# A change to a kernel

A Trainium2 kernel in raw Bass. Each change is traced through the code before it is run; then its result is given, and at the end why.

## The inputs

From the reference program:

~~~python
D_MODEL = 2048
BATCH = 1
SEQ = 256
DEPTH = 1
N_META = 16
GRID_W = 64
ROW_WIN = 8
COL_WIN = 16
NA_HEAD_DIM = 64
NA_WIDTH = D_MODEL // 2
NA_HEADS = NA_WIDTH // NA_HEAD_DIM
SSM_WIDTH = D_MODEL // 2
SSM_GROUP = 16
SSM_GROUPS = SSM_WIDTH // SSM_GROUP
SSM_STATE = 64
DT_MIN = 1e-3
DT_MAX = 1e-1
D_FF = ((8 * D_MODEL // 3 + 255) // 256) * 256
CONV_W = 3
RMS_EPS = 1e-6
IN_SPLITS = [NA_WIDTH, 2 * NA_WIDTH, 3 * NA_WIDTH, 3 * NA_WIDTH + SSM_WIDTH,
             3 * NA_WIDTH + SSM_WIDTH + D_MODEL]
IN_COLS = 3 * NA_WIDTH + SSM_WIDTH + 2 * D_MODEL
kernel_name = "hybrid_natten_s5_convffn_encoder"
_drawn_inputs = setup_inputs
def setup_inputs(seed: int = 0) -> dict:
    key = jax.random.key(seed)
    ks = jax.random.split(key, 24)
    f32 = jnp.float32
    G, N, C = SSM_GROUPS, SSM_STATE, SSM_GROUP
    def nrm(k, shape, scale):
        return jax.random.normal(k, shape, f32) * scale
    n_idx = jnp.arange(N, dtype=f32)
    lam_re = -0.5 + 0.01 * jax.random.normal(ks[5], (DEPTH, 2, G, N), f32)
    lam_im = math.pi * n_idx + 0.01 * jax.random.normal(ks[6], (DEPTH, 2, G, N), f32)
    log_step = jax.random.uniform(ks[7], (DEPTH, 2, G), f32, math.log(DT_MIN), math.log(DT_MAX))
    b_scale = (2.0 * C) ** -0.5
    c_scale = (2.0 * N) ** -0.5
    return {
        "x": nrm(ks[0], (BATCH, SEQ, D_MODEL), 1.0),
        "meta_tokens": nrm(ks[1], (N_META, D_MODEL), 1.0),
        "norm1_g": 1.0 + nrm(ks[2], (DEPTH, D_MODEL), 0.02),
        "w_in": nrm(ks[3], (DEPTH, D_MODEL, IN_COLS), D_MODEL ** -0.5),
        "na_rpb": nrm(ks[4], (DEPTH, NA_HEADS, 2 * ROW_WIN - 1, 2 * COL_WIN - 1), 0.02),
        "ssm_lam_re": lam_re,
        "ssm_lam_im": lam_im,
        "ssm_log_step": log_step,
        "ssm_b_re": nrm(ks[8], (DEPTH, 2, G, N, C), b_scale),
        "ssm_b_im": nrm(ks[9], (DEPTH, 2, G, N, C), b_scale),
        "ssm_c_re": nrm(ks[10], (DEPTH, 2, G, C, N), c_scale),
        "ssm_c_im": nrm(ks[11], (DEPTH, 2, G, C, N), c_scale),
        "ssm_d": nrm(ks[12], (DEPTH, SSM_WIDTH), 1.0),
        "w_glu": nrm(ks[13], (DEPTH, SSM_WIDTH, SSM_WIDTH), SSM_WIDTH ** -0.5),
        "w_proj_na": nrm(ks[14], (DEPTH, NA_WIDTH, D_MODEL), NA_WIDTH ** -0.5),
        "w_proj_ssm": nrm(ks[15], (DEPTH, SSM_WIDTH, D_MODEL), SSM_WIDTH ** -0.5),
        "w_out": nrm(ks[16], (DEPTH, D_MODEL, D_MODEL), D_MODEL ** -0.5),
        "norm2_g": 1.0 + nrm(ks[17], (DEPTH, D_MODEL), 0.02),
        "w_up": nrm(ks[18], (DEPTH, D_MODEL, 2 * D_FF), D_MODEL ** -0.5),
        "conv_w": nrm(ks[19], (DEPTH, CONV_W, D_FF), CONV_W ** -0.5),
        "conv_b": nrm(ks[20], (DEPTH, D_FF), 0.01),
        "w_down": nrm(ks[21], (DEPTH, D_FF, D_MODEL), D_FF ** -0.5),
        "final_g": 1.0 + nrm(ks[22], (D_MODEL,), 0.02),
    }
def setup_inputs(seed=0):
    import zlib
    import numpy as np
    out = dict(_drawn_inputs(seed))
    spreads = {}
    factors = {'norm1_g': 8.0,
     'na_rpb': 23.808,
     'ssm_lam_re': 64.0,
     'ssm_lam_im': 27.286,
     'ssm_log_step': 25.911,
     'ssm_b_re': 39.76,
     'ssm_b_im': 39.432,
     'ssm_c_re': 39.392,
     'ssm_c_im': 39.568,
     'norm2_g': 3.647,
     'conv_b': 23.946,
     'final_g': 7.971}
    for name, (base, spread) in spreads.items():
        noise = np.random.default_rng([zlib.crc32(name.encode()), seed]).standard_normal(out[name].shape)
        drawn = base * np.exp(spread * noise) if base else spread * noise
        out[name] = __import__('jax').numpy.asarray(drawn.astype(out[name].dtype))
    for name, factor in factors.items():
        out[name] = (out[name] * factor).astype(out[name].dtype)
    return out
~~~

## The kernel

This version passes the check below. Parts that the changes do not touch are left out, as marked.

~~~python
import math
from contextlib import ExitStack
import numpy as np
import concourse.bass as bass
from concourse import mybir
D_MODEL = 2048
SEQ = 256
N_META = 16
GRID_W = 64
ROW_WIN = 8
COL_WIN = 16
DH = 64
HEADS = (D_MODEL // 2) // DH
HALF = D_MODEL // 2
GROUP = 16
GROUPS = HALF // GROUP
STATE = 64
D_FF = ((8 * D_MODEL // 3 + 255) // 256) * 256
# ... lines 19 to 21 left out
DIRS = 2
P = 128
L = N_META + SEQ
LIVE = N_META - 2
NL = L - LIVE
KT = D_MODEL // P
KH = HALF // P
FT = D_FF // P
DEPTH = 4
UNIT = 1024
CB = 256
HB = 512
UKT = UNIT // CB
X_PARTS = ((0, 2), (2, 4), (4, 8), (8, 12), (12, 16))
# ... lines 36 to 38 left out
CHUNK = 4
NCH = L // CHUNK
PAIRS = GROUPS // 2
GSLOTS = 3
WSLOTS = 2
PB = P // (2 * GROUP)
TG = P // GROUP
# ... lines 46 to 53 left out
WK = N_META + GRID_ROWS * KCOLS
NB = WK - P
KB = P // 2
KA = WK - KB
KEYS_A = (slice(0, KA), slice(KB, WK))
TWO_PI_HI = 6.28125
TWO_PI_MID = 0.0019350051879882812
# ... lines 61 to 67 stand in the diff
    ACT = mybir.ActivationFunctionType
    ALU = mybir.AluOpType
    AX = mybir.AxisListType
    ds = bass.ds
    q_d = nc.dram_tensor("q_scratch", [KH, P, SEQ], F, kind="Internal").ap()
    k_d = nc.dram_tensor("k_scratch", [KH, P, 2 * WK], F, kind="Internal").ap()
# ... lines 74 to 79 stand in the diff
        def sem(name):
            return ctx.enter_context(nc.semaphore(name))
        base = (nc.sbuf_base + 31) // 32 * 32
        cursor = [base]
        def keep(name, shape, dt=F):
            t = nc.alloc_sbuf_tensor_at(name, shape, dt, offset=cursor[0])
            cursor[0] += (int(np.prod(shape[1:])) * 4 + 31) // 32 * 32
# ... lines 87 to 101 left out
        ident = keep("ident", [P, P])
# ... lines 103 to 109 left out
        sgm = keep("half_signs", [P, 2])
        eye = keep("same_channel", [P, 2, GROUP])
        arena = (cursor[0] + 31) // 32 * 32
        def at(name, off, shape, dt=F):
            assert off % 32 == 0 and arena + off + int(np.prod(shape[1:])) * 4 <= nc.sbuf_usable_end, (name, off)
            return nc.alloc_sbuf_tensor_at(name, shape, dt, offset=arena + off)
        X = at("scan_states", 0, [P, NCH // 2, DIRS * GROUPS, 2])
        prm = at("params", 0, [P, 24, P])
        pw = at("powers", 12288, [P, CHUNK + 1, 2, P])
# ... lines 119 to 128 left out
        U2 = at("u_chunks", o_y + 8704, [P, PAIRS, NCH])
        R1 = at("b_states", 52736, [P, DIRS * GROUPS, GROUP])
        C1 = at("c_states", 60928, [P, DIRS * GROUPS, GROUP])
        C2 = at("c_swapped", 69120, [P, DIRS * GROUPS, GROUP])
        pwG1 = at("pow_out", 77312, [P, DIRS * GROUPS, CHUNK])
        pwG2 = at("pow_out_im", 79360, [P, DIRS * GROUPS, CHUNK])
        aa = at("chunk_step", 81408, [P, 2, DIRS * GROUPS])
# ... lines 136 to 147 stand in the diff
        yl = at("y_loaded", o_y, [P, KH, CHUNK, NCH])
        yT = at("y_ssm", 87744, [P, KH, L])
        anh = at("attn_hi", 44032, [P, KH, NL], R)
        anl = at("attn_lo", 44032 + 8256, [P, KH, NL], R)
        strip = nc.alloc_sbuf_tensor_at("lag_strip", [P, 2, LAGS, GROUP], F, offset=o_sq)
        qm = nc.alloc_sbuf_tensor_at("q_meta", [P, KH, 2], F, offset=o_sq + 896)
        km = nc.alloc_sbuf_tensor_at("k_meta", [P, KH, N_META], F, offset=o_sq + 960)
# ... lines 155 to 160 left out
        S = at("scores", 80128, [P, 4, WK])
# ... lines 162 to 184 left out
        ps = ctx.enter_context(nc.psum_tensor("ps", [P, 8, 512], F))
# ... lines 186 to 191 left out
        s_tab = [sem(f"state_tables_loaded_{n}") for n in "bc"]
# ... lines 193 to 216 left out
        s_u = sem("u_chunks_ready")
        s_kev = sem("qkv_block_copied")
        s_kst = [sem(f"qk_stored_{i}") for i in range(2)]
        s_vtd = sem("v_block_copied")
        s_vtp = sem("v_transposed")
# ... lines 222 to 229 stand in the diff
        s_scan = sem("scan_done")
        s_gm = sem("g_made")
        s_kps = sem("strip_summed")
        s_st = sem("strip_masked")
        s_yps = sem("y_summed")
# ... lines 235 to 328 left out
        def bias_load(eng, b):
            if b > 1:
                eng.wait_ge(s_bm, b - 1)
            eng.dma_start(bi[:, b % 2, :, :], near_bias[b]).then_inc(s_bl[b % 2], 16)
        @block.sync
        def _(sp):
            def x_load(n):
                first, last = X_PARTS[n]
                sp.dma_start(x0T[:, first:last, :], tokens[:, first:last, :]).then_inc(s_x[n], 16)
            def load(base_u, k, src):
                if isinstance(base_u, int) and base_u + k < DEPTH:
                    pass
                else:
                    sp.wait_ge(s_lo, base_u + (k - DEPTH + 1))
# ... lines 343 to 345 left out
                sp.dma_start(dst, src).then_inc(s_raw[k % DEPTH], 16)
# ... lines 347 to 360 left out
            first_load(5)
            x_load(4)
            first_load(6)
            first_load(7)
            sp.dma_start(prm[:, 0:3, :], ssm_params).then_inc(s_par, 16)
# ... lines 366 to 372 stand in the diff
                else:
                    for h in range(2):
                        sp.dma_start(swapped[64 * h:64 * h + 64, gs, :], src[64 - 64 * h:128 - 64 * h, gs, :])\
                          .then_inc(s_tab[n], 16)
            for k in range(8):
                load_in(U_U, 3 * HALF, 1, (k,))
# ... lines 379 to 386 stand in the diff
                if k == 0:
                    sp.wait_ge(s_ust, 16 * 4)
# ... lines 389 to 396 stand in the diff
                if 8 <= u < 12:
                    table_load(1, u - 8)
            for i in range(ITERS_IN):
                load_in(U_Q, 0, i)
            def y_store(t):
                sp.wait_ge(s_yge, t + 1)
                sp.dma_start(y_d[t, :, :, :, :, :].rearrange("b g j c n -> (g j c) b n"),
                             U2[:, PB * t:PB * (t + 1), :]).then_inc(s_yst[t % 2], 16)
            def y_load(t):
                sp.wait_ge(s_yst[t % 2], 16 * (t // 2 + 1))
                for j in range(CHUNK):
                    sp.dma_start(yl[:, t, j, :], y_d[t, :, :, j, :, :].rearrange("b g c n -> (b g) c n")).then_inc(s_yl, 16)
            for i in range(4):
                load_in(U_G, 4 * HALF, i)
            for t in range(KH):
# ... lines 412 to 415 left out
                if t == 2:
                    for n in range(2):
                        sp.wait_ge(s_kst[n], 16 * 8)
                        sp.wait_ge(s_vst[n], 16 * 4)
                    sp.wait_ge(s_gm, KH // 2)
# ... lines 421 to 423 left out
                elif t == 5:
                    sp.wait_ge(s_gm, KH)
# ... lines 426 to 446 left out
            with sp.Fori(0, FT // 4) as i:
                for k in range(16):
                    col = i * (2 * CB) + ((k // 8) * CB + (k % 8 // 4) * D_FF)
                    load(U_UP + 16 * i, k, kblock(w_up[0], col, k % 4))
            for half in range(2):
                with sp.Fori(0, FT // 4) as i:
                    for k in range(4):
                        src = w_down[0][ds(i * (4 * P) + k * P, P), half * UNIT:(half + 1) * UNIT]
                        load((U_DOWN + FT * half) + 4 * i, k, src)
            for h in range(2):
                sp.wait_ge(s_oc[h], 1)
                sp.dma_start(out[0, 0:P, h * HALF:(h + 1) * HALF], otok[:, 0, h * HALF:(h + 1) * HALF]).then_inc(s_out, 16)
            for c in range(2):
                for h in range(2):
                    sp.wait_ge(s_oc[h], c + 2)
                    sp.dma_start(out[0, P:SEQ, cols_of(h, c)], otok[:, 1, cols_of(h, c)]).then_inc(s_out, 16)
            sp.wait_ge(s_out, 96)
        def hi_unit(act, base_u, k):
# ... lines 465 to 467 left out
            act.activation(slot(whi, k), slot(raw, k), ACT.Copy).then_inc(s_hi, 1)
        def lo_unit(pool, base_u, k):
            pool.wait_ge(s_hi, base_u + (k + 1))
            pool.tensor_tensor(slot(wlo, k), slot(raw, k), slot(whi, k).bitcast(F), ALU.subtract).then_inc(s_lo, 1)
# ... lines 472 to 476 left out
        def _(pool):
# ... lines 478 to 515 left out
            def bias_reach(b):
# ... lines 517 to 519 left out
                for ht in range(4):
                    last = pool.tensor_tensor(
# ... lines 522 to 541 left out
        def _(act):
# ... lines 543 to 554 left out
            def x_hi(n):
                act.wait_ge(s_x[n], 16)
                for k in range(*X_PARTS[n]):
                    act.activation(hnh[:, k, :], x0T[:, k, :], ACT.Copy, scale=gains[:, k:k + 1]).then_inc(s_nh, 1)
# ... lines 559 to 602 left out
            def v_copy(i, k):
# ... lines 604 to 610 left out
                act.activation(vm[:, 4 * i + 2 * k:4 * i + 2 * k + 2, :].rearrange("p a b -> p (a b)"),
                               ps[0:N_META, b, 0:CB], ACT.Copy, scale=tsp[0:N_META, 0:1]).then_inc(s_vcp, 1)
            def v_store(i, k):
                act.wait_ge(s_vcp, 2 * i + (k + 1 + SEED))
                col = i * (2 * CB) + k * CB
                act.dma_start(v_d[:, :, col:col + CB].rearrange("h p c -> p h c"), vst[k][0:KA, 0:2, :]).then_inc(s_vst[k], 16)
                act.dma_start(o_d[:, col:col + CB], vst[k][:, 2, :]).then_inc(s_vst[k], 16)
            def v_blocks(i):
                for k in range(2):
# ... lines 620 to 624 left out
                    for h in range(2):
                        last = act.activation(window(stg[:, k, :, :], h), window_source(2 * k, h), ACT.Copy)
                    last.then_inc(s_vtd, 1)
# ... lines 628 to 630 left out
                    elif i:
                        v_copy(i - 1, 1)
                        v_store(i - 1, 1)
            for i in range(ITERS_IN):
                v_blocks(i)
            v_copy(ITERS_IN - 1, 1)
            def store_block(n):
# ... lines 638 to 657 stand in the diff
            act.wait_ge(s_pd, 1)
            for t in range(KH):
# ... lines 660 to 667 stand in the diff
                    hi_unit(act, U_K + DEPTH, 2 * t + 3)
            def q_copy(n):
                act.wait_ge(s_used, U_Q + 4 * (n + 1))
                act.wait_ge(s_kst[n % 2], 32 * (n // 2 + 2))
                banks = 2 * ((n + 1) % 2)
# ... lines 673 to 675 left out
                act.activation(qm[:, 2 * n:2 * n + 2, :], ps[:, banks:banks + 2, 0:2], ACT.Copy).then_inc(s_qev, 1)
# ... lines 677 to 679 left out
            def gate_copy(n):
                act.wait_ge(s_used, U_G + 4 * (n + 1))
                banks = 2 * ((n + 1) % 2)
                act.activation(gate_na[:, 2 * n:2 * n + 2, :], ps[:, banks:banks + 2, 0:NL], ACT.Copy).then_inc(s_ga, 1)
# ... lines 684 to 694 left out
            for t in range(KH):
                hi_unit(act, U_G + 4 * G_SCAN + DEPTH, t)
                act.wait_ge(s_yps, t + 1)
                act.activation(U2[:, PB * t:PB * (t + 1), :], ps[:, 4:4 + PB, 0:NCH], ACT.Gelu_apprx_tanh).then_inc(s_yge, 1)
            def att_exp(b):
                act.wait_ge(s_nm, b + 1 + SEED)
                for ht in range(4):
                    last = act.activation(S[:, ht, :], S[:, ht, :], ACT.Exp,
                                          bias=stat[:, 0, ht:ht + 1], accum_out=stat[:, 1, ht:ht + 1])
                last.then_inc(s_e, 1)
            def att_hi(b):
                act.wait_ge(s_pv, b + 1 + SEED)
                for t in range(2):
                    last = act.activation(by_query(anh[:, b, 2:NL])[:, t, :, :],
                                          ps[:, t, 2 * WK:2 * WK + P].rearrange("p (r c) -> p r c", c=QCOLS), ACT.Copy)
                last.then_inc(s_ah, 1)
# ... lines 711 to 713 left out
            def y_order():
# ... lines 715 to 717 left out
                act.activation(ygh[:, :, :], yT[:, :, LIVE:L], ACT.Copy).then_inc(s_ygh, 1)
# ... lines 719 to 733 left out
            act.activation(ptm[:, :], ps[0:N_META, 2, 0:2 * HEADS], ACT.Copy).then_inc(s_m6, 1)
# ... lines 735 to 739 left out
            for q in range(2):
# ... lines 741 to 755 left out
                for m in range(4):
                    act.wait_ge(s_z, 4 * q + m + 1)
                    act.activation(zh[:, 4 * q + m, :], mt[:, m, :], ACT.Copy).then_inc(s_zh, 1)
# ... lines 759 to 849 left out
        def _(dve):
            for seeded in (s_nl, s_g, s_nm, s_al, s_mx, s_h1, s_fm, s_fl):
                dve.sem_inc(seeded, SEED)
            def lo(unit):
                lo_unit(dve, U_U, unit)
# ... lines 855 to 879 left out
            def gate_block(gate, f, two_banks):
                dve.tensor_tensor(gate[:, f:f + 2, :], two_banks,
                                  rstd[:, LIVE:L].unsqueeze(1).to_broadcast([P, 2, NL]), ALU.mult).then_inc(s_g, 1)
            def u_block(n):
                dve.wait_ge(s_used, U_U + max(4 * (n + 1), 7 + n))
                bank = U_BANKS[n]
                src = ps[:, bank:bank + 2, 0:L].rearrange("p k (c j) -> p k j c", j=CHUNK)
                by = rstd[:, :].rearrange("p (c j) -> p j c", j=CHUNK).unsqueeze(1).to_broadcast([P, 2, CHUNK, NCH])
                dve.tensor_tensor(un[:, 2 * n:2 * n + 2, :, :], src, by, ALU.mult).then_inc(s_u, 1)
            def k_block(n):
# ... lines 890 to 897 left out
                dve.tensor_tensor(km[:, 2 * n:2 * n + 2, :], ps[:, 0:2, 0:N_META],
                                  rstd[:, 0:N_META].unsqueeze(1).to_broadcast([P, 2, N_META]), ALU.mult).then_inc(s_kev, 1)
            def norm(which, n):
                dve.wait_ge(s_ss, which + 1)
                dve.tensor_scalar(rstd[:, 0:n], ps[:, 6, 0:n], 1.0 / D_MODEL, EPS, ALU.mult, ALU.add).then_inc(s_var, 1)
# ... lines 903 to 906 left out
            def mul(o, a, b):
                dve.tensor_tensor(o, a, b, ALU.mult)
# ... lines 909 to 940 left out
            dve.tensor_scalar(v(10), v(5), 1.0 / (2 * math.pi), ROUND, ALU.mult, ALU.add).then_inc(s_pcp, 1)
# ... lines 942 to 954 left out
            dve.tensor_scalar(qsc[0:2, 2:3], ps[0:2, 7, 6:7], SCALE, None, ALU.mult).then_inc(s_tsp, 1)
# ... lines 956 to 961 left out
            mul(a1[0], v(6), v(10))
            mul(a1[1], v(6), v(8))
            dve.drain()
            cmul(a2, a1, a1, tmp)
            lo(17)
            cmul((pw[:, 3, 0, :], pw[:, 3, 1, :]), a2, a1, tmp)
# ... lines 968 to 973 stand in the diff
            mul(v(17), v(1), v(1))
            dve.drain()
            dve.tensor_tensor(v(16), v(16), v(17), ALU.add)
            mul(v(18), v(15), v(0))
            mul(v(19), a1[1], v(1))
            mul(v(20), a1[1], v(0))
            mul(v(21), v(15), v(1))
# ... lines 981 to 997 left out
            lo(22)
            mul(parts[2], w_re, q_im)
            mul(parts[3], w_im, q_re)
            dve.drain()
            dve.tensor_tensor(gq[:, 1:CHUNK, 0, :], parts[0], parts[1], ALU.subtract)
            dve.tensor_tensor(gq[:, 1:CHUNK, 1, :], parts[2], parts[3], ALU.add)
            dve.drain()
# ... lines 1005 to 1014 stand in the diff
            dve.tensor_scalar(aa[:, 1, :], pw[:, CHUNK, 1, :], sgm[:, 1:2], None, ALU.mult)
            dve.drain()
            dve.memset(X[:, 0, :, 0], 0.0).then_inc(s_pd, 1)
            dve.wait_ge(s_const, 2)
            for b in range(PB):
                rs = slice(32 * b, 32 * b + 32)
                dve.tensor_copy(eye[rs, :, :].rearrange("p g c -> p (g c)"), ident[rs, rs])
            shape = [P, DIRS, TG, CHUNK, GROUP]
            def by_tile(table, t):
# ... lines 1024 to 1026 left out
            def matrices(dst, pa, ta, pb, tb, t, pick):
                o = dst.rearrange("p d e (j c) -> p d e j c", c=GROUP)
                u = t1[:, :, :, :].rearrange("p d e (j c) -> p d e j c", c=GROUP)
                for d in range(DIRS):
                    mul(o[:, d], by_tile(pa, t)[:, d].unsqueeze(3).to_broadcast(shape[:1] + shape[2:]),
                        pick(ta, t)[:, d].unsqueeze(2).to_broadcast(shape[:1] + shape[2:]))
                    mul(u[:, d], by_tile(pb, t)[:, d].unsqueeze(3).to_broadcast(shape[:1] + shape[2:]),
                        pick(tb, t)[:, d].unsqueeze(2).to_broadcast(shape[:1] + shape[2:]))
# ... lines 1035 to 1052 stand in the diff
            w_make(1)
            lo(34)
            lo(35)
            def s_copy(t):
                dve.wait_ge(s_sps, t + 1)
                src = ps[:, 6:8, 0:PB * NCH].rearrange("p g (b n m) -> p g b n m", b=PB, m=2)[:, :, :, ::-1, ::-1]
                for m in range(2):
                    last = dve.tensor_copy(arriving(1, t, m), src[:, :, :, 0:NCH // 2 - m, m])
                last.then_inc(s_ssb, 1)
            for t in range(KH):
# ... lines 1063 to 1072 left out
                elif t == KH - 2:
                    dve.wait_ge(s_tab[1], 96)
# ... lines 1075 to 1092 left out
            dve.nop().then_inc(s_scan, 1)
            def strip_out(t):
# ... lines 1095 to 1100 left out
                same = strip[:, :, CHUNK - 1, :]
                dve.scalar_tensor_tensor(out=same, in0=eye[:, :, :], scalar=dcol[:, t:t + 1], in1=same,
                                         op0=ALU.mult, op1=ALU.add).then_inc(s_st, 1)
# ... lines 1104 to 1133 left out
            def att_scores(b):
# ... lines 1135 to 1139 left out
                for t in range(2):
                    last = dve.scalar_tensor_tensor(out=S[:, t:4:2, :], in0=ps[:, 0:2, WK * t:WK * (t + 1)],
# ... lines 1142 to 1145 left out
            def att_norm(b):
# ... lines 1147 to 1149 left out
                for ht in range(4):
                    last = dve.tensor_scalar(S[:, ht, :], S[:, ht, :], stat[:, 1, ht:ht + 1], None, ALU.mult)
# ... lines 1152 to 1158 left out
            def att_lo(b):
                dve.wait_ge(s_ah, b + 1)
                for t in range(2):
                    last = dve.tensor_tensor(by_query(anl[:, b, 2:NL])[:, t, :, :],
# ... lines 1163 to 1240 left out
            for i in range(4):
                for k in range(2):
                    dve.wait_ge(s_used, 8 * i + (U_OUT + 4 * (k + 1)))
                    for m in range(2):
                        h = xT[:, ds(4 * i + (2 * k + m), 1), LIVE:L].rearrange("p k n -> p (k n)")
                        last = dve.tensor_tensor(h, h, ps[:, 2 * k + m, 0:NL], ALU.add)
# ... lines 1247 to 1305 left out
            for t in range(2):
                h2_add(t, 1, 0)
                h2_gain(t, 1, 0)
                if t:
                    dve.wait_ge(s_dn, 4)
                    for half in range(2):
                        dve.tensor_tensor(htok[:, 1, cols_of(1, 1)][:, half_of(half)], otok[:, 1, cols_of(1, 1)][:, half_of(half)],
                                          ps[:, 7, half_of(half)], ALU.add).then_inc(s_h2, 1)
# ... lines 1314 to 1329 left out
        def _(pe):
            for seeded in (s_pv, s_vtp):
                pe.sem_inc(seeded, SEED)
            mm = nc.tensor.matmul
            def half_unit(base_u, k, q, units, m, xh, xl, lo, n, bank, by_tile=False):
                if m == 0:
                    pe.wait_ge(s_lo, base_u + (k + 1))
                for t in range(UKT):
# ... lines 1338 to 1345 left out
                    ins = mm(o, slot(wlo, k)[:, cols], xh[:, kt, lo:lo + n], start=False, stop=kt == units * UKT - 1)
                if m == 1:
                    ins.then_inc(s_used, 1)
# ... lines 1349 to 1367 left out
            def scale_sum():
                pe.wait_ge(s_xss, 4)
                mm(ps[:, 6, 0:L], ones[:, :], sq[:, 0, :], start=True, stop=True).then_inc(s_ss, 1)
            def scale_transposes():
# ... lines 1372 to 1379 left out
                nc.tensor.transpose(ps[0:2, 7, 6:7], prq[0:1, SEQ:SEQ + 2], ident[0:1, 0:1]).then_inc(s_ptp, 1)
# ... lines 1381 to 1383 left out
            def v_transposes(i, k):
# ... lines 1385 to 1389 left out
                for m in range(2):
                    for t in range(2):
                        first = WK * t + KB * t
                        nc.tensor.transpose(ps[0:KA, b, t * CB + m * P:t * CB + (m + 1) * P],
                                            stg[:, k % 2, m, first:first + KA], ident[:, :])
                    ins = nc.tensor.transpose(ps[:, b + 1, m * P:(m + 1) * P], stg[:, k % 2, m, KA:KA + P], ident[:, :])
                ins.then_inc(s_vtp, 1)
            def v_blocks(i, start):
                for k in range(2):
                    if start and k:
                        pe.wait_ge(s_u, 4)
                    pe.wait_ge(s_vtd, 2 * i + (k - 1 + SEED))
# ... lines 1402 to 1424 stand in the diff
                for d in range(DIRS):
# ... lines 1426 to 1438 stand in the diff
            for t in range(KH):
                chunk_in(t)
                if t + 1 < KH:
# ... lines 1442 to 1450 stand in the diff
                elif n:
                    pe.wait_ge(s_qev, n - 1)
                product(U_Q, 4 * n, 4, hnh, hnl, LIVE, NL, (2 * ((n + 1) % 2), 2 * ((n + 1) % 2) + 1))
            for n in range(G_SCAN):
                if n < 2:
                    pe.wait_ge(s_qev, 3 + n)
                else:
# ... lines 1458 to 1463 stand in the diff
                for d in (1, 0):
                    for b in range(PB):
                        o = ps[32 * b:32 * b + 32, 2, 0:2 * LAGS * GROUP].rearrange("p (g s) -> p g s", g=2)
                        first = (CHUNK - 1) * GROUP * (1 - d)
                        ins = mm(o[:, :, first:first + CHUNK * GROUP],
                                 R1[:, GROUPS * d + TG * t + 2 * b:GROUPS * d + TG * t + 2 * b + 2, :].rearrange("p g c -> p (g c)"),
                                 Gn[:, t % GSLOTS, d, 2 * b:2 * b + 2, :], start=d == 1, stop=d == 0, skip_group_check=True)
                ins.then_inc(s_kps, 1)
            def chunk_out(t):
# ... lines 1473 to 1481 left out
                for j in range(CHUNK):
                    for b in range(PB):
                        rs = slice(32 * b, 32 * b + 32)
                        for g in range(2):
                            ins = mm(ps[64 * g:64 * g + 64, 4 + b, 0:NCH],
                                     strip[rs, g, CHUNK - 1 - j:2 * CHUNK - 1 - j, :].rearrange("p l c -> p (l c)"),
                                     un[rs, t, j, :], start=False, stop=j == CHUNK - 1, skip_group_check=True)
                ins.then_inc(s_yps, 1)
# ... lines 1490 to 1511 left out
            def meta_scores():
                pe.wait_ge(s_yge, KH)
                for h in range(HEADS):
                    b, hh = h // 2, h % 2
                    hs = slice(DH * hh, DH * (hh + 1))
                    ins = mm(ps[0:2, 4 + hh, b * N_META:(b + 1) * N_META], qm[hs, b, :], km[hs, b, :], start=True, stop=True)
                ins.then_inc(s_m1, 1)
            def scores(b):
# ... lines 1520 to 1523 left out
                for t in range(2):
                    for hh in range(2):
                        hs = slice(DH * hh, DH * (hh + 1))
                        ins = mm(ps[:, hh, WK * t:WK * (t + 1)], qs[hs, j, t * P:(t + 1) * P],
                                 ks[hs, j, WK * t:WK * (t + 1)], start=True, stop=True)
                ins.then_inc(s_qk, 1)
            def probs_t(b):
# ... lines 1531 to 1536 left out
                for hh in range(2):
                    first = 2 * WK * hh + KA
                    ins = nc.tensor.transpose(ps[:, 5, P * hh:P * (hh + 1)], joint[:, first:first + P], ident[:, :])
                ins.then_inc(s_ptps, 1)
            def values(b):
# ... lines 1542 to 1544 left out
                for part in range(2):
                    for t in range(2):
                        other = slice(KB * t, KB * (t + 1))
                        for hh in range(2):
                            hs = slice(DH * hh, DH * (hh + 1))
                            o = ps[hs, t, 2 * WK:2 * WK + P]
                            if part == 0:
                                col = slice(P * (2 * hh + t), P * (2 * hh + t + 1))
                                mm(o, va[0:KA, j, t, hs], PA[0:KA, col], start=True, stop=False, skip_group_check=True)
                            else:
                                ins = mm(o, vb[other, j, hs], PB2[other, P * hh:P * (hh + 1)], start=False, stop=True,
# ... lines 1556 to 1579 left out
            for h in range(HEADS):
                b, hh = h // 2, h % 2
                ins = nc.tensor.transpose(ps[0:N_META, 2, 2 * h:2 * h + 2], sm[:, hh, b, :], ident[0:2, 0:2])
# ... lines 1583 to 1586 left out
            for h in range(HEADS):
                b, hh = h // 2, h % 2
                hs = slice(DH * hh, DH * (hh + 1))
                ins = mm(ps[hs, 3, 2 * b:2 * b + 2], vm[:, b, hs], ptm[:, 2 * h:2 * h + 2], start=True, stop=True)
# ... lines 1591 to 1613 left out
            def norm_sum():
                pe.wait_ge(s_sqa, KT)
                mm(ps[:, 6, 0:NL], ones[:, :], sqj[:, 0:NL], start=True, stop=True).then_inc(s_ss, 1)
# ... lines 1617 to 1632 left out
            def h1_transposes(h):
                for t in range(2):
                    for c in range(2):
                        for k in range(4):
                            ins = nc.tensor.transpose(ps[:, 4 + 2 * t + c, k * P:(k + 1) * P],
                                                      xT[:, 8 * h + 4 * c + k, N_META + t * P:N_META + (t + 1) * P], ident[:, :])
                        ins.then_inc(s_ht, 1)
            pe.wait_ge(s_fm, FT - 2 + SEED)
            for kt in range(FT):
                pe.wait_ge(s_lo, U_DOWN + kt + 1)
                pe.wait_ge(s_fl, kt + 1 + SEED)
                for t in range(2):
                    for c in range(2):
                        ins = down(0, kt, t, c)
                ins.then_inc(s_used, 1)
# ... lines 1648 to 1654 left out
            for kt in range(FT - DEPTH):
                pe.wait_ge(s_lo, U_DOWN + FT + kt + 1)
                for t in range(2):
                    for c in range(2):
                        ins = down(1, kt, t, c)
                ins.then_inc(s_used, 1)
            for kt in range(FT - DEPTH, FT):
                pe.wait_ge(s_lo, U_DOWN + FT + kt + 1)
                for c in range(2):
                    ins = down(1, kt, 0, c)
                    if kt == FT - 1:
                        ins.then_inc(s_dn, 1)
            for c in range(2):
                for kt in range(FT - DEPTH, FT):
                    ins = down(1, kt, 1, c)
                ins.then_inc(s_dn, 1)
# ... lines 1671 to 1673 left out
def _near_bias(rpb):
# ... lines 1675 to 1682 left out
    return np.stack(by_half, axis=4).reshape(HEADS // 2, P, 4, GRID_ROWS * KCOLS)
def layouts(inputs):
    a = {name: np.asarray(inputs[name]) for name in inputs}
    tokens = np.concatenate([a["meta_tokens"], a["x"][0]], axis=0)
    lam_step = [a["ssm_lam_re"][0], a["ssm_lam_im"][0],
                np.broadcast_to(a["ssm_log_step"][0][:, :, None], (DIRS, GROUPS, STATE))]
    by_state = np.stack([v.transpose(2, 0, 1).reshape(STATE, DIRS * GROUPS) for v in lam_step], axis=1)
# ... lines 1690 to 1695 stand in the diff
        "ssm_params": np.concatenate([by_state, by_state], axis=0),
        "skip_cols": _by_partition(a["ssm_d"][0]),
# ... lines 1698 to 1703 stand in the diff
    for name in _WEIGHTS:
        out[name] = a[name]
    return {name: np.ascontiguousarray(v) for name, v in out.items()}
def kernel(**inputs):
    import numpy as _np
# ... lines 1709 to 1720 left out
~~~

## The check

Each version is built for the chip and then run in the instruction-level simulator with its race detector on. The run must end, and the outputs must be finite and agree with the reference within bounds. A version can fail by a data race, a semaphore race, a deadlock, NaN or inf, wrong values, a read of memory that it has not written, or a refusal by the build. The simulator fills memory that was never written with NaN and refuses most reads of bytes that still belong to an earlier tile.

## Change 1, to the kernel above

~~~diff
--- before.py
+++ after.py
@@ -61,7 +61,7 @@
 TWO_PI_LO = 2 * math.pi - TWO_PI_HI - TWO_PI_MID
 ROUND = 1.5 * 2 ** 23
 PI_BELOW = 3.1415925
-def encoder_block(nc, tokens, gain_cols, ssm_params, skip_cols, conv_cols, b_rows, c_rows, near_bias, w_in, w_glu,
+def encoder_block(nc, tokens, gain_cols, ssm_params, skip_cols, conv_cols, b_rows, b_cols, c_rows, near_bias, w_in, w_glu,
                   w_proj_na, w_proj_ssm, w_out, w_up, w_down, final_g, out):
     F = mybir.dt.float32
     R = mybir.dt.float32r
@@ -74,6 +74,7 @@
     v_d = nc.dram_tensor("v_scratch", [2, KA, HALF], F, kind="Internal").ap()
     o_d = nc.dram_tensor("v_other_scratch", [P, HALF], F, kind="Internal").ap()
     u_d = nc.dram_tensor("u_scratch", [KH, P, CHUNK, NCH], F, kind="Internal").ap()
+    p_d = nc.dram_tensor("power_scratch", [KH, DIRS, PB, 2 * CHUNK, P], F, kind="Internal").ap()
     y_d = nc.dram_tensor("y_scratch", [KH, PB, 2, CHUNK, GROUP, NCH], F, kind="Internal").ap()
     ctx = ExitStack()
     with ctx:
@@ -136,12 +137,11 @@
         dcol = at("d_columns", 82432, [P, KH])
         gmask = at("group_mask", 82560, [P, 2, LAGS, GROUP])
         t1 = at("t1", 83456, [P, DIRS, TG, CHUNK * GROUP])
-        R2 = at("b_swapped", 87552, [P, DIRS * GROUPS, GROUP])
-        pwW1 = at("pow_in", 95744, [P, DIRS * GROUPS, CHUNK])
-        pwW2 = at("pow_in_im", 97792, [P, DIRS * GROUPS, CHUNK])
         xsq = (tr, at("x_squares", o_y + 8704, [P, DEPTH, L]))
-        Wn = at("w_nat", 99840, [P, WSLOTS, DIRS, TG, CHUNK * GROUP])
-        WT = at("w_tr", 108032, [P, DIRS, PB, P])
+        BT = at("b_by_channel", 87552, [P, WSLOTS, DIRS, PB, 2, STATE])
+        PT = at("powers_by_channel", 95744, [P, WSLOTS, DIRS, PB, 2, STATE])
+        WT = at("w_in_states", 103936, [P, WSLOTS, DIRS, PB, 2, STATE])
+        pst = at("powers_by_group", 95744, [P, CHUNK, 2, STATE])
         stg = at("qkv_stage", 112128, [P, 2, 2, 2 * WK])
         Gn = at("g_nat", 87552, [P, GSLOTS, DIRS, TG, CHUNK * GROUP])
         gate_na = at("gate_na", 101888, [P, KT, NL])
@@ -222,8 +222,12 @@
         s_vcp = sem("v_copied")
         s_vst = [sem(f"v_stored_{i}") for i in range(2)]
         s_wm = sem("w_made")
-        s_wtp = sem("w_transposed")
-        s_wts = sem("w_copied")
+        s_pwk = sem("powers_known")
+        s_pwt = sem("powers_transposed")
+        s_pwc = sem("powers_copied")
+        s_pws = sem("powers_stored")
+        s_bt = [sem(f"b_by_channel_loaded_{n}") for n in range(WSLOTS)]
+        s_pt = [sem(f"powers_by_channel_loaded_{n}") for n in range(WSLOTS)]
         s_sps = sem("chunk_inputs_summed")
         s_ssa = sem("chunk_inputs_copied_fwd")
         s_ssb = sem("chunk_inputs_copied_bwd")
@@ -366,7 +370,7 @@
             sp.dma_start(dcol[:, :], skip_cols).then_inc(s_par, 16)
             sp.dma_start(cvw[:, :], conv_cols).then_inc(s_par, 16)
             def table_load(n, piece):
-                same, swapped, src = ((R1, R2, b_rows), (C1, C2, c_rows))[n]
+                same, swapped, src = ((R1, None, b_rows), (C1, C2, c_rows))[n]
                 gs = slice(GROUPS * (piece % 2), GROUPS * (piece % 2 + 1))
                 if piece < 2:
                     sp.dma_start(same[:, gs, :], src[:, gs, :]).then_inc(s_tab[n], 16)
@@ -379,8 +383,16 @@
                 if k == 4:
                     sp.wait_ge(s_nl, KT + SEED)
                     sp.wait_ge(s_xsq, 4)
-                if k >= 4:
+                if 4 <= k < 6:
                     table_load(0, k - 4)
+            def w_load(t):
+                n = t % WSLOTS
+                if t >= WSLOTS:
+                    sp.wait_ge(s_wm, t - WSLOTS + 1)
+                sp.dma_start(BT[:, n, :, :, :, :].rearrange("p d b r n -> p (d b r n)"), b_cols[t]).then_inc(s_bt[n], 16)
+                for q in range(2 * CHUNK):
+                    sp.dma_start(PT[GROUP * q:GROUP * (q + 1), n, :, :, :, :].rearrange("p d b r n -> p (d b) (r n)"),
+                                 p_d[t, :, :, q, :].rearrange("d b x -> (d b) x").unsqueeze(0).to_broadcast([GROUP, DIRS * PB, P])).then_inc(s_pt[n], 16)
             load_in(U_V, 2 * HALF, 0)
             for k in range(8):
                 load_in(U_V, 2 * HALF, 1, (k,))
@@ -389,8 +401,18 @@
                 g, j = k // CHUNK, k % CHUNK
                 sp.dma_start(U2[64 * g + GROUP * j:64 * g + GROUP * (j + 1), :, :],
                              u_d[:, :, j, :].rearrange("k (b g c) n -> g c (k b) n", b=PB, g=2)[g]).then_inc(s_u2, 16)
+            sp.wait_ge(s_pwc, 1)
+            for d in range(DIRS):
+                sp.dma_start(p_d[:, d, :, :, :].rearrange("t b (g j) x -> t (b g) (j x)", g=2),
+                             pst[64 * d:64 * d + 64, :, :, :].rearrange("(t q) j r n -> t q (j r n)", t=KH)).then_inc(s_pws, 16)
             for u in range(16):
                 load_in(U_K, HALF, u // 8, (u % 8,))
+                if u == 0:
+                    sp.wait_ge(s_pws, 32)
+                if u < 2:
+                    w_load(u)
+                elif u % 2 == 1:
+                    w_load((u + 1) // 2)
                 if u == 8:
                     for n in range(2):
                         sp.wait_ge(s_vst[n], 16 * 4)
@@ -638,20 +660,12 @@
                 act.wait_ge(s_kev, n + 1)
                 for m in range(2):
                     act.dma_start(k_d[2 * n + m, :, :], stg[:, n % 2, m, :]).then_inc(s_kst[n % 2], 16)
-            def wt_copy(t):
-                act.wait_ge(s_wtp, t + 1)
-                if t:
-                    act.wait_ge(s_sps, t)
-                for d in range(DIRS):
-                    last = act.activation(WT[:, d, :, :].rearrange("p b s -> p (b s)"), ps[:, 2 + d, :], ACT.Copy)
-                last.then_inc(s_wts, 1)
             def s_copy(t):
                 act.wait_ge(s_sps, t + 1)
                 src = ps[:, 4:6, 0:PB * NCH].rearrange("p g (b n m) -> p g b n m", b=PB, m=2)
                 for m in range(2):
                     last = act.activation(arriving(0, t, m), src[:, :, :, 0:NCH // 2 - m, m], ACT.Copy)
                 last.then_inc(s_ssa, 1)
-            wt_copy(0)
             v_store(ITERS_IN - 1, 1)
             hi_unit(act, U_K + DEPTH, 0)
             hi_unit(act, U_K + DEPTH, 1)
@@ -660,8 +674,6 @@
                 s_copy(t)
                 if 2 * t + 2 < 16:
                     hi_unit(act, U_K + DEPTH, 2 * t + 2)
-                if t + 1 < KH:
-                    wt_copy(t + 1)
                 if t % 2 == 1:
                     store_block(t // 2)
                 if 2 * t + 3 < 16:
@@ -968,6 +980,7 @@
             u_block(3)
             lo(18)
             cmul((pw[:, 4, 0, :], pw[:, 4, 1, :]), a2, a2, tmp)
+            dve.nop().then_inc(s_pwk, 1)
             lo(19)
             dve.tensor_scalar(v(15), a1[0], 1.0, None, ALU.subtract)
             mul(v(16), v(0), v(0))
@@ -1005,10 +1018,7 @@
             for d in range(DIRS):
                 lo(23 + d)
                 dq = slice(GROUPS * d, GROUPS * (d + 1))
-                kin = pw[:, 1:CHUNK + 1, :, dq] if d else pw[:, CHUNK:0:-1, :, dq]
                 kout = gq[:, CHUNK - 1::-1, :, dq] if d else gq[:, :, :, dq]
-                dve.tensor_copy(pwW1[:, dq, :], kin[:, :, 0, :].rearrange("p k q -> p q k"))
-                dve.tensor_scalar(pwW2[:, dq, :], kin[:, :, 1, :].rearrange("p k q -> p q k"), sgm[:, 0:1], None, ALU.mult)
                 dve.tensor_scalar(pwG1[:, dq, :], kout[:, :, 0, :].rearrange("p k q -> p q k"), sgm[:, 1:2], None, ALU.mult)
                 dve.tensor_scalar(pwG2[:, dq, :], kout[:, :, 1, :].rearrange("p k q -> p q k"), -1.0, None, ALU.mult)
             dve.tensor_copy(aa[:, 0, :], pw[:, CHUNK, 0, :])
@@ -1035,18 +1045,37 @@
                 dve.drain()
                 return dve.tensor_tensor(dst, dst, t1[:, :, :, :], ALU.add)
             def w_make(t):
+                n = t % WSLOTS
+                dve.wait_ge(s_bt[n], 16 * (t // WSLOTS + 1))
+                dve.wait_ge(s_pt[n], 16 * 2 * CHUNK * (t // WSLOTS + 1))
                 if t >= WSLOTS:
-                    dve.wait_ge(s_wtp, t - WSLOTS + 1)
-                matrices(Wn[:, t % WSLOTS, :, :, :], pwW1, R1, pwW2, R2, t, by_tile).then_inc(s_wm, 1)
+                    dve.wait_ge(s_sps, t - WSLOTS + 1)
+                flat = lambda table: table[:, n, :, :, :, :].rearrange("p d b r n -> p (d b) r n")
+                by_re, by_im = (flat(PT)[:, :, r:r + 1, :].to_broadcast([P, DIRS * PB, 2, STATE]) for r in range(2))
+                part = t1[:, :, :, :].rearrange("p d e (r n) -> p (d e r n)", n=STATE)\
+                    .rearrange("p (q r n) -> p q r n", r=2, n=STATE)
+                mul(flat(WT), by_re, flat(BT))
+                mul(part, by_im, flat(BT)[:, :, ::-1, :])
+                dve.drain()
+                dve.tensor_tensor(flat(WT)[:, :, 0, :], flat(WT)[:, :, 0, :], part[:, :, 0, :], ALU.subtract)
+                dve.tensor_tensor(flat(WT)[:, :, 1, :], flat(WT)[:, :, 1, :], part[:, :, 1, :], ALU.add).then_inc(s_wm, 1)
                 dve.drain()
             def g_make(t):
                 if t >= GSLOTS:
                     dve.wait_ge(s_yps, t - GSLOTS + 1)
                 matrices(Gn[:, t % GSLOTS, :, :, :], pwG1, C1, pwG2, C2, t, tile_of).then_inc(s_gm, 1)
                 dve.drain()
-            for n in range(25, 32):
+            lo(25)
+            lo(26)
+            dve.wait_ge(s_pwt, 1)
+            upper = [ps[:, 5 + 2 * h, CB:2 * CB].rearrange("p (k x) -> p k x", k=2) for h in range(2)]
+            by_j = pst[:, :, :, :].rearrange("p j r n -> p j (r n)")
+            for h in range(2):
+                dve.tensor_copy(by_j[64:128, 2 * h:2 * h + 2, :], upper[h][64:128])
+                last = dve.tensor_copy(by_j[0:64, 2 - 2 * h:4 - 2 * h, :], upper[h][0:64, ::-1, :])
+            last.then_inc(s_pwc, 1)
+            for n in range(27, 32):
                 lo(n)
-            dve.wait_ge(s_tab[0], 96)
             w_make(0)
             lo(32)
             lo(33)
@@ -1402,23 +1431,23 @@
                     product(U_V + 8 * i, 4 * k, 4, hnh, hnl, 0, L, (2 * k, 2 * k + 1))
                     if k or not start:
                         v_transposes(i, k - 1)
+            def power_transposes():
+                pe.wait_ge(s_pwk, 1)
+                for k in range(CHUNK):
+                    for r in range(2):
+                        col = CB + P * (k % 2) + STATE * r
+                        ins = nc.tensor.transpose(ps[:, 5 + 2 * (k // 2), col:col + STATE], pw[0:STATE, 1 + k, r, :],
+                                                  ident[0:STATE, 0:STATE])
+                ins.then_inc(s_pwt, 1)
             v_blocks(0, True)
+            power_transposes()
             with pe.Fori(1, ITERS_IN) as i:
                 v_blocks(i, False)
             def dense(u, xlo, n, banks):
                 for m in range(2):
                     half_unit(U_U, u, u % 4, 4, m, hnh, hnl, xlo, n, banks + m)
-            def w_trans(t):
+            def chunk_in(t):
                 pe.wait_ge(s_wm, t + 1)
-                if t:
-                    pe.wait_ge(s_wts, t)
-                for d in range(DIRS):
-                    for b in range(PB):
-                        ins = nc.tensor.transpose(ps[:, 2 + d, P * b:P * (b + 1)],
-                                                  Wn[:, t % WSLOTS, d, 2 * b:2 * b + 2, :].rearrange("p g s -> p (g s)"), ident[:, :])
-                ins.then_inc(s_wtp, 1)
-            def chunk_in(t):
-                pe.wait_ge(s_wts, t + 1)
                 if t:
                     pe.wait_ge(s_ssa, t)
                     pe.wait_ge(s_ssb, t)
@@ -1426,13 +1455,12 @@
                     for b in range(PB):
                         for g in range(2):
                             hs = slice(64 * g, 64 * g + 64)
-                            ins = mm(ps[:, 4 + 2 * d + g, NCH * b:NCH * (b + 1)], WT[hs, d, b, :], U2[hs, PB * t + b, :],
+                            ins = mm(ps[:, 4 + 2 * d + g, NCH * b:NCH * (b + 1)], WT[hs, t % WSLOTS, d, b, :, :].rearrange("p r n -> p (r n)"), U2[hs, PB * t + b, :],
                                      start=True, stop=True)
                 ins.then_inc(s_sps, 1)
             pe.wait_ge(s_vtd, 3 + SEED)
             dense(U_K, 0, L, 0)
             v_transposes(ITERS_IN - 1, 1)
-            w_trans(0)
             dense(U_K + 1, 0, L, 0)
             pe.wait_ge(s_vcp, 4 + SEED)
             pe.wait_ge(s_u2, 16 * 8)
@@ -1442,9 +1470,7 @@
                     if t % 2 == 1:
                         pe.wait_ge(s_kev, (t + 1) // 2)
                     dense(U_K + 2 * t + 2, 0, L, 0)
-                    w_trans(t + 1)
                     dense(U_K + 2 * t + 3, 0, L, 0)
-            pe.wait_ge(s_wts, KH)
             for n in range(4):
                 if n == 1:
                     pe.wait_ge(s_kev, 4)
@@ -1458,6 +1484,7 @@
                     pe.wait_ge(s_ga, n - 1)
                 product(U_G, 4 * n, 4, hnh, hnl, LIVE, NL, (2 * ((n + 1) % 2), 2 * ((n + 1) % 2) + 1))
             def kernels(t):
+                pe.wait_ge(s_tab[0], 32)
                 pe.wait_ge(s_gm, t + 1)
                 if t:
                     pe.wait_ge(s_st, t)
@@ -1690,6 +1717,9 @@
     b = [v[0].transpose(2, 0, 1, 3).reshape(STATE, DIRS * GROUPS, GROUP) for v in (a["ssm_b_re"], a["ssm_b_im"])]
     c = [v[0].transpose(3, 0, 1, 2).reshape(STATE, DIRS, KH, GROUPS // KH, GROUP).transpose(0, 2, 1, 3, 4)
          .reshape(STATE, DIRS * GROUPS, GROUP) for v in (a["ssm_c_re"], a["ssm_c_im"])]
+    b_cols = np.stack([a["ssm_b_re"][0], a["ssm_b_im"][0]]).reshape(2, DIRS, KH, PB, 2, STATE, GROUP)
+    b_cols = np.broadcast_to(b_cols.transpose(2, 4, 6, 1, 3, 0, 5)[:, :, None],
+                             (KH, 2, CHUNK, GROUP, DIRS, PB, 2, STATE))
     out = {
         "tokens": tokens.T.reshape(KT, P, L).transpose(1, 0, 2),
         "gain_cols": np.concatenate([_by_partition(a["norm1_g"][0]), _by_partition(a["norm2_g"][0])], axis=1),
@@ -1698,6 +1728,7 @@
         "conv_cols": np.concatenate([_by_partition(a["conv_w"][0, n]) for n in range(CONV_W)]
                                     + [_by_partition(a["conv_b"][0])], axis=1),
         "b_rows": np.concatenate(b, axis=0),
+        "b_cols": b_cols.reshape(KH, P, DIRS * PB * 2 * STATE),
         "c_rows": np.concatenate(c, axis=0),
         "near_bias": _near_bias(a["na_rpb"][0]),
     }
~~~

### Trace

1. Hunks in order.
 - Signature gains `b_cols`.
 - `p_d` DRAM scratch [8, 2, 4, 8, 128].
 - `R2`, `pwW1`, `pwW2`, `Wn` and the old `WT` go. `BT`, `PT`, `WT` (two slots each) and `pst` arrive.
 - `s_wtp` and `s_wts` go. `s_pwk`, `s_pwt`, `s_pwc`, `s_pws`, `s_bt[2]`, `s_pt[2]` arrive.
 - `table_load(0, …)` shrinks to two pieces, k = 4 and 5.
 - `w_load(t)` is defined. SP stores `pst` to `p_d` and calls `w_load` inside the 16-trip K loop.
 - ACT loses `wt_copy`.
 - DVE gains a nop on `s_pwk`, a rewritten `w_make` and a copy of PSUM banks 5 and 7 into `pst`.
 - PE gains `power_transposes` and loses `w_trans`. `chunk_in` reads the slotted `WT`, and `kernels` waits `s_tab[0]` for 32.
 - The host builds `b_cols`.

2. Space. `BT` has 2·2·4·2·64 = 2048 floats, 8192 B: 87552 to 95744. `PT` runs 95744 to 103936 and `WT` 103936 to 112128, where `stg` begins. `pst` takes 2048 B at 95744, inside `PT` slot 0. Could a `PT` load overwrite `pst` before its store has read it? At u = 0 SP runs `sp.wait_ge(s_pws, 32)` before `w_load(0)`, and the two stores add 16 each. That is ordered.

3. Host rows. The stack has axes (re/im, d, t, b, g, n, c). The transpose gives (t, g, c, d, b, re/im, n), and the broadcast inserts j between g and c. Rows are therefore 64g + 16j + c, the row order of `U2`. The final shape is (8, 128, 1024). The first index of `b_cols` runs 0 to 7.

4. Powers. Transpose k puts power k+1 in bank 5 + 2(k//2), column 256 + 128(k%2) + 64r. For d = 1, `by_j[64:128, 2h:2h+2]` gives j the power j+1, the old `pw[:, 1:CHUNK + 1]`. For d = 0, h = 0 puts powers 2, 1 at j = 2, 3 and h = 1 puts 4, 3 at j = 0, 1, the old reversed order. The values agree.

5. Arithmetic in `w_make`. `by_re` times `BT` gives (pr·br, pr·bi). `part` is (pi·bi, pi·br) through `::-1`. Subtracting for r = 0 and adding for r = 1 gives the complex product. `t1` holds 1024 floats, which is 8·2·64. The `dve.drain()` stands before the dependent ops. This is right.

6. `dve.nop().then_inc(s_pwk, 1)`: can it fire before the power writes land? The Trainium skill's PSUM page says that a nop's increment is no completion signal, while a drain waits for idle. `cmul`'s body is left out. Its result `a2` is read by the next `cmul` with only `lo(17)` between, which suggests a drain at its end, but the printed lines do not settle it.

7. Banks 5 and 7. `v_transposes` writes `ps[:, b + 1, m * P:(m + 1) * P]`, columns 0 to 255. The new transposes write columns 256 to 511 of banks 5 and 7. Could DVE read bank 5 or 7 while PE writes the low half, or ACT reads it? After `s_pwt`, PE goes on to `v_blocks(1)` with no wait on `s_pwc`. The PSUM page makes the hazard one of bank and quadrant, not address. The value of b is in left-out lines, so this is a possible conflict, not a proved one.

8. The `p_d` store. `pst[64 * d:64 * d + 64, …].rearrange("(t q) j r n -> t q (j r n)", t=KH)` has dim 0 stepping 8 partitions and dim 1 stepping one. The skill's DMA page warns that a non-leading dim stepping partitions mis-addresses. The two dims could merge into one of 64, but nothing printed shows whether they do. This stays an open risk.

9. Progress. SP waits `s_pwc` after issuing units up to U_U + 31. Unit 31 needs `s_lo` for unit 27, which DVE makes after its `pst` copy. That copy needs `s_pwt`, and PE needs units only up to 23 there; DVE has made 24, 25 and 26 by then. No cycle. `w_make(0)` needs `s_pt[0]` at 128, which is 8 loads of 16, issued at u = 0 once unit 32's slot is free at unit 28, made before `w_make(0)`. That moves forward.

10. The calls of `w_load`, by hand. The lines are `if u < 2: w_load(u)` and `elif u % 2 == 1: w_load((u + 1) // 2)`, in `for u in range(16)`.
 - u = 0: t = 0. u = 1: t = 1. u = 2: none. u = 3: t = 2.
 - u = 5, 7, 9, 11: t = 3, 4, 5, 6. u = 13: t = 7.
 - u = 15: (15 + 1)//2 = 8, so `w_load(8)`.

 Is there a guard on t < KH? Inside `w_load` the only test is `if t >= WSLOTS`, which adds a wait for `s_wm` at 7. Then comes `b_cols[t]` with t = 8. KH = 1024/128 = 8, so the last legal index is 7. The next lines take `p_d[t, :, :, q, :]`, also with t = 8 in a first dim of 8. Both sources lie a full block past the end of their DRAM tensors. The loop is plain Python, so the index is met while the program is traced, on every schedule.

11. Even with no check on the index, the ninth load writes `BT` slot 0 and `PT` slot 0, which `Gn` covers at 87552 to 99840. No `w_make(8)` consumes it, and `s_wm` at 7 does not cover `w_make(7)` or the later `g_make` writes. That consequence lies behind the bad index.

12. Remaining removals. `gate_na` overlays `WT`; its copies wait on `s_used` for U_G units, which PE increments after `chunk_in(7)`, and matmuls complete in program order. `kernels` reads `R1` after `s_tab[0]` reaches 32, and two pieces give 32. Both close.

13. Weighing. The bank sharing in step 7 and the partition split in step 8 depend on unseen facts. The call `w_load(8)` depends on nothing but printed lines, and comes before any run. The forecast is an access out of bounds on `b_cols[8]`, most likely reported as the index is formed. A builder refusal is the nearest other name for the same fault.

Verdict before the run: it reads memory that it has not written, or goes out of bounds (chance of passing: 4 in 100).

### Result

The version was refused by the build.

~~~text
AssertionError: Cannot rearrange SBTensorHandle or PSumTensorHandle across different partitions
  line 1749, in kernel: encoder_block(nc, *args)
  line 337, in encoder_block: @block.sync
  line 407, in _: pst[64 * d:64 * d + 64, :, :, :].rearrange("(t q) j r n -> t q (j r n)", t=KH)).then_inc(s_pws, 16)
~~~

## Trying a fix

Step 8 named the construct: line 407 splits the 64 partitions of `pst` into `(t q)`, and the message refuses a rearrange across partitions. A store per direction and t needs no split, giving 16 stores and a wait for 256. Step 10's `w_load(8)` is mended as well.

~~~diff
--- before.py
+++ after.py
@@ -404,13 +404,15 @@
             sp.wait_ge(s_pwc, 1)
             for d in range(DIRS):
-                sp.dma_start(p_d[:, d, :, :, :].rearrange("t b (g j) x -> t (b g) (j x)", g=2),
-                             pst[64 * d:64 * d + 64, :, :, :].rearrange("(t q) j r n -> t q (j r n)", t=KH)).then_inc(s_pws, 16)
+                for t in range(KH):
+                    first = GROUPS * d + TG * t
+                    sp.dma_start(p_d[t, d, :, :, :].rearrange("b (g j) x -> (b g) (j x)", g=2),
+                                 pst[first:first + TG, :, :, :].rearrange("q j r n -> q (j r n)")).then_inc(s_pws, 16)
             for u in range(16):
                 load_in(U_K, HALF, u // 8, (u % 8,))
                 if u == 0:
-                    sp.wait_ge(s_pws, 32)
+                    sp.wait_ge(s_pws, 16 * DIRS * KH)
                 if u < 2:
                     w_load(u)
-                elif u % 2 == 1:
+                elif u % 2 == 1 and (u + 1) // 2 < KH:
                     w_load((u + 1) // 2)
                 if u == 8:
~~~

Each store now takes 8 whole partitions, 64d + 8t onward, and writes rows b, g of `p_d[t, d]`, so both sides have shape [8, 512]. Sixteen stores add 256, which the changed wait asks for before `PT` covers `pst`. Loads run from t = 0 to 7 only. The remaining risks are the nop on `s_pwk`, which rests on the left-out body of `cmul`, the shared banks 5 and 7, and later rearranges not yet reached by the build. Chance of passing: 66 in 100.

The patched version failed with a data race.

~~~text
PsumBankConflict: PSUM bank conflict (core 0): Activation READ(ps) and the earlier PE WRITE(ps) both use PSUM bank 5, partitions 0-31, and nothing orders them: the earlier instruction is PE instruction #607 and engine Activation is only synchronized with PE instructions through #603. Two engines may not access one 2048-byte PSUM bank within the same 32-partition quadrant at the same time, reads included and whether or not their bytes overlap (here partitions 0-127 on PE and 0-127 on Activation): the bank is one single-ported RAM per partition and the hardware does not arbitrate. On trn2 the NEFF runs to completion and NRT reports TRAINIUM_NC_ERROR_TYPE_PSUM_COLLISION (NRT_EXEC_COMPLETED_WITH_ERR, code 1004), a colliding read can return corrupted data and a colliding Activation or DVE write is mostly dropped; measured for every pairing of a PE write, an Activation read or write and a DVE read or write in one block, clean across quadrants and across banks. Order the two with a semaphore wait, or put them on different banks. (neuron-cc's scheduler fences such pairs, in a pass concourse 
~~~

### A second try, on top of the first

The run shows the first try's cause was right: the rearrange is gone and the bank sharing of step 7 now shows. By the message, Activation reads bank 5 while synchronized only through PE #603, and PE #607 also writes bank 5. The first four of the eight new transposes write bank 5 and directly follow `v_transposes(0, 0)`, so #604 to #607 are likely these four. The reader is then likely `v_copy(0, 0)`, which reads `b + 1`. Disjoint columns do not help, as the rule goes by bank and quadrant. The repair tried here is to hold the new transposes until that copy has ended, which raises `s_vcp` to 1 + SEED. `v_store(0, 0)` waits for the same count. The message is cut after the advice. On the other side, the next block needs `lo(27)`, which DVE makes after its copies into `pst`.

~~~diff
--- before.py
+++ after.py
@@ -1436,4 +1436,5 @@
             def power_transposes():
                 pe.wait_ge(s_pwk, 1)
+                pe.wait_ge(s_vcp, 1 + SEED)
                 for k in range(CHUNK):
                     for r in range(2):
~~~

PE writes banks 5 and 7 only after the first V copy has ended, and DVE reads them after `s_pwt`. PE's next `v_transposes` follows unit 27, which DVE makes after reading both banks. A cycle seems unlikely: the first V copy needs the products and transposes PE has issued before this wait. The left-out waits of `v_copy`, the nop on `s_pwk` and later parts that no run has reached keep this uncertain. Chance of passing: 66 in 100.

The patched version passed the check.

The pass confirms the three repairs together; none was tested alone, and the patched version was not run on a chip. The added wait cures the bank conflict and gives up the overlap of the new transposes with the first V copy. "PE writes banks 5 and 7 only after the first V copy" holds for the new transposes alone: `v_transposes` writes bank `b + 1` before that copy. Which copy read bank 5 was guessed from left-out lines.

## Why change 1 failed

Line 407 splits the partition axis of an SBUF tile into two dims, and the builder refuses a rearrange across partitions. The Trainium skill's page on DMA states the rule behind it: the SBUF side of a DMA takes its partitions from dim 0 only. Before the change the powers stayed in their partitions: `pwW1` and `pwW2` were filled by rearranging free axes only, and no store of `pst` existed.

The second fault was hidden behind the refusal. The Trainium skill's page on PSUM makes the hazard one of bank and 32-partition quadrant, for any two engines and whatever the columns. Before the change, nothing at this point wrote the upper half of bank 5; PE went from `v_blocks(0, True)` to the next V block. The new transposes waited for `s_pwk`, which comes from DVE and orders nothing against Activation's read.

On a chip. The build refuses this version, so no program exists and nothing reaches a chip.

The trace in hindsight. Step 8 found the line and the dim-0 rule, then left it "an open risk" because the two dims might merge into one of 64. The destination, `"t b (g j) x -> t (b g) (j x)"`, keeps t and (b g) apart, and `(t q)` is an explicit split of the partition axis. That was enough to rank this line first.

Step 10's arithmetic is right, and the patched version adds `(u + 1) // 2 < KH`. But that call comes later in the same traced body, so step 13 ranked a later fault above an earlier one and forecast an access out of bounds.

Step 7 asked the right question, and the first try's run answered it: Activation read bank 5 with no order against PE's new write. The first patch mended steps 8 and 10 and left step 7 as it was. The nop on `s_pwk` from step 6 is untouched in the patched version, and the check passed with it.

To carry over. When a change stores or loads an SBUF tile through a `rearrange`, check that the pattern does not split the first (partition) axis into two output dims. Among faults raised while the kernel is traced, rank them by their order in the traced body. When a change puts new PE writes into the unused columns of a PSUM bank, find every other engine that reads or writes that bank in the same 32-partition quadrants, and the wait that orders each access.
